# A change to a kernel

A Trainium2 kernel in Tile. Each change is traced through the code before it is run; then its result is given, and at the end why.

## The inputs

From the reference program:

~~~python
D_MODEL = 2048
BATCH = 1
SEQ = 256
DEPTH = 1
D_MIX = D_MODEL
HEAD_DIM = 64
NSA_HEADS = 16
NSA_KV_GROUPS = 2
NSA_REP = NSA_HEADS // NSA_KV_GROUPS
NSA_WIDTH = NSA_HEADS * HEAD_DIM
KV_WIDTH = NSA_KV_GROUPS * HEAD_DIM
CMP_BLOCK = 32
CMP_STRIDE = 16
CMP_HIDDEN = 256
SEL_BLOCK = 64
SEL_TOPK = 16
WINDOW = 512
Q_BLOCK = 128
FORCED_SCORE = 1.0e4
SSM_WIDTH = D_MIX - NSA_WIDTH
SSM_HEADDIM = 64
SSM_HEADS = SSM_WIDTH // SSM_HEADDIM
SSM_GROUPS = 4
SSM_REP = SSM_HEADS // SSM_GROUPS
SSM_STATE = 128
CONV_WIDTH = 4
CHUNK = 256
XBC_WIDTH = SSM_WIDTH + 2 * SSM_GROUPS * SSM_STATE
ROPE_THETA = 500000.0
ROT_DIM = HEAD_DIM // 4
N_EXPERT_GROUPS = 4
EXPERTS_PER_GROUP = 8
N_EXPERTS = N_EXPERT_GROUPS * EXPERTS_PER_GROUP
EXPERT_TOPK = 2
D_EXPERT = 512
MOE_BLOCK = 128
DEEPNORM_ALPHA = (2 * DEPTH) ** 0.25
DEEPNORM_BETA = (8 * DEPTH) ** -0.25
NORM_EPS = 1e-5
PROJ_WIDTHS = (NSA_WIDTH, 6 * KV_WIDTH, 3 * NSA_HEADS, SSM_WIDTH, XBC_WIDTH, SSM_HEADS)
~~~

The reference program's inputs, by name, type and shape:

~~~text
x: float32 [1, 256, 2048]
positions: int32 [1, 256]
w_in: float32 [1, 2048, 4928]
cmp_k_pe: float32 [1, 32, 64]
cmp_k_w1: float32 [1, 2048, 256]
cmp_k_b1: float32 [1, 256]
cmp_k_w2: float32 [1, 256, 64]
cmp_v_pe: float32 [1, 32, 64]
cmp_v_w1: float32 [1, 2048, 256]
cmp_v_b1: float32 [1, 256]
cmp_v_w2: float32 [1, 256, 64]
conv_w: float32 [1, 4, 1, 2048]
conv_b: float32 [1, 2048]
dt_bias: float32 [1, 16]
a_log: float32 [1, 16]
d_skip: float32 [1, 16]
ssm_norm_w: float32 [1, 1024]
w_out: float32 [1, 2048, 2048]
ln1_g: float32 [1, 2048]
ln1_b: float32 [1, 2048]
w_router_group: float32 [1, 2048, 4]
b_router_group: float32 [1, 4]
w_router_expert: float32 [1, 2048, 32]
b_router_expert: float32 [1, 32]
w_gate: float32 [1, 32, 2048, 512]
w_up: float32 [1, 32, 2048, 512]
w_down: float32 [1, 32, 512, 2048]
ln2_g: float32 [1, 2048]
ln2_b: float32 [1, 2048]
~~~

## The kernel

This version passes the check below. Parts that the changes do not touch are left out, as marked.

~~~python
import math
from contextlib import ExitStack
import numpy as np
import concourse.bass as bass
import concourse.tile as tile
from concourse import mybir
from concourse._compat import with_exitstack
F32 = mybir.dt.float32
F32R = mybir.dt.float32r
BF16 = mybir.dt.bfloat16
I32 = mybir.dt.int32
AF = mybir.ActivationFunctionType
OP = mybir.AluOpType
X = mybir.AxisListType.X
PSUM = bass.MemoryType.PSUM
P = 128
T = 256
D = 2048
KT = D // P
NEG = -1.0e30
ALPHA = 2.0 ** 0.25
EPS = 1e-5
TINY = float(np.finfo(np.float32).tiny)
INV_FREQ = (np.float32(500000.0) ** (-np.arange(0, 16, 2, dtype=np.float32) / np.float32(16))).astype(np.float32)
# ... lines 25 to 27 left out
MAGIC = 12582912.0
NE = 32
CAP = 64
FE = 512
NBLK = 7
RAW = (0, 1, 2, 3)
SPLIT = ((4, 5), (6, 7), (8, 9))
XT_HI, XT_LO = (10, 11), (12, 13)
QS = (14, 15)
KS = 16
YN_HI, YN_LO = 17, 18
XBC = (19, 20)
XTOK = (19, 20)
EARLY, CMP = 16, 19
CW1 = ((14, 15), (17, 18))
KHL, QHL = 20, (17, 20)
DXS, U2, ZS = 14, 15, 16
YS_HI, YS_LO = 10, 11
ACC = (12, 13)
HP = (17, 18)
RT = 19
XGS = 19
RING = (20, 14, 16, 15, 21, 22, 0, 1, 2, 3, 8, 9, 4, 5, 6, 7, 10, 11)
OVER = (4, 5, 6, 7)
def bcast_rows(ap, n=P):
    return bass.AP(tensor=ap.tensor, offset=ap.offset, ap=[[0, n]] + [list(d) for d in ap.ap])
@with_exitstack
def block_kernel(ctx: ExitStack, tc: tile.TileContext, I: dict, out: bass.AP):
    nc = tc.nc
    pe, dve, act, pool = nc.tensor, nc.vector, nc.scalar, nc.gpsimd
    consts = ctx.enter_context(tc.tile_pool(name="consts", bufs=1))
    big = ctx.enter_context(tc.tile_pool(name="big", bufs=1))
    ps = ctx.enter_context(tc.tile_pool(name="ps", bufs=1, space=PSUM))
    ctx.enter_context(tc.manual_schedule())
    BANKS = {"acc": 3, "s": 2, "t": 2, "o": 1}
    def bank(tag, name, dt=F32):
        return ps.tile([P, 512], dt, name=name, tag=tag, bufs=BANKS[tag])
    extra = {}
    def slot(i, name, dt=F32):
        if i > 20:
            return extra[0].tile([P, 2048], dt, name=name, tag=f"s{i}")
        return big.tile([P, 2048], dt, name=name, tag=f"s{i}")
    def f(ap):
        return ap.bitcast(F32)
    w_in, w_out = I["w_in"][0], I["w_out"][0]
    x_tok = [slot(XTOK[a], f"xtok{a}") for a in range(2)]
    def load_x(c):
        for a in range(2):
            nc.sync.dma_start(x_tok[a][:, c * 512:(c + 1) * 512], I["x"][0][a * P:(a + 1) * P, c * 512:(c + 1) * 512])
    early = slot(EARLY, "early")
    w_gd = early[:, :KT * 64].rearrange("p (k c) -> p k c", c=64)
    ident = consts.tile([P, P], F32, name="ident")
# ... lines 80 to 83 left out
    fr = fctx.enter_context(tc.tile_pool(name="front", bufs=1))
    wk = fctx.enter_context(tc.tile_pool(name="fwork", bufs=2))
# ... lines 86 to 89 left out
    pos_i = fr.tile([P, 2], I32, name="pos_i")
    nc.scalar.dma_start(pos_i, I["positions"][0].rearrange("(a p) -> p a", p=P))
    posc_i = fr.tile([16, 1], I32, name="posc_i")
# ... lines 93 to 95 left out
    dtb = fr.tile([P, 16], F32, name="dtb")
    nega = fr.tile([P, 16], F32, name="nega")
    dsk = fr.tile([P, 16], F32, name="dsk")
    cw2v = fr.tile([P, 2, 64], F32, name="cw2v")
    off, at = {}, 0
    for n, r in rows:
        off[n] = at
        at += r
    def load_gd(c):
        r = slice(512 * c, 512 * (c + 1))
        nc.sync.dma_start(w_gd[:, 4 * c:4 * c + 4, 0:48], w_in[r, 1792:1840].rearrange("(k p) c -> p k c", p=P))
        nc.sync.dma_start(w_gd[:, 4 * c:4 * c + 4, 48:64], w_in[r, 4912:4928].rearrange("(k p) c -> p k c", p=P))
    def load_small():
        for n, r in rows:
            a = I[n]
            nc.sync.dma_start(prm[off[n]:off[n] + r, :], bass.AP(tensor=a.tensor, offset=a.offset, ap=[[P, r], [1, P]]))
        for j, n in enumerate(("ln1_g", "ln1_b")):
            nc.gpsimd.dma_start(prm2[16 * j:16 * j + 16, :], I[n][0].rearrange("(k p) -> k p", p=P))
        nc.gpsimd.dma_start(dtb, bcast_rows(I["dt_bias"][0]))
        nc.gpsimd.dma_start(nega, bcast_rows(I["a_log"][0]))
        nc.gpsimd.dma_start(dsk, bcast_rows(I["d_skip"][0]))
        nc.gpsimd.dma_start(cw2v, I["cmp_v_w2"][0].rearrange("(k p) c -> p k c", p=P))
        nc.gpsimd.dma_start(ln1[:, 0], I["ln1_g"][0].rearrange("(p k) -> p k", p=P))
        nc.gpsimd.dma_start(ln1[:, 1], I["ln1_b"][0].rearrange("(p k) -> p k", p=P))
    identb = fr.tile([P, P], BF16, name="identb")
    identr = fr.tile([P, P], F32R, name="identr")
    maskb = fr.tile([P, P], BF16, name="maskb")
    dve.memset(maskb, 0.0)
    pool.affine_select(maskb, maskb, pattern=[[-1, P]], compare_op=OP.is_ge, fill=NEG, base=0,
                       channel_multiplier=1)
    sel = fr.tile([P, 2, 64], F32, name="sel")
    dve.memset(sel, 1.0)
    for j in range(2):
        pool.affine_select(sel[:, j], sel[:, j], pattern=[[-2, 64]], compare_op=OP.is_equal, fill=0.0, base=-j,
                           channel_multiplier=1)
    tri = fr.tile([P, T], F32, name="tri")
    dve.memset(tri, 1.0)
    pool.affine_select(tri, tri, pattern=[[1, T]], compare_op=OP.is_ge, fill=0.0, base=0,
                       channel_multiplier=-1)
    cm01 = fr.tile([P, 2, 16], F32, name="cm01")
    dve.memset(cm01, 1.0)
    pool.affine_select(cm01, cm01, pattern=[[P, 2], [-16, 16]], compare_op=OP.is_ge, fill=0.0, base=-31,
                       channel_multiplier=1)
    blockm = fr.tile([P, 8], F32, name="blockm")
    dve.memset(blockm, 1.0)
    pool.affine_select(blockm, blockm, pattern=[[-16, 8]], compare_op=OP.is_ge, fill=0.0, base=0,
                       channel_multiplier=1)
    pool.affine_select(blockm, blockm, pattern=[[16, 8]], compare_op=OP.is_ge, fill=0.0, base=15,
                       channel_multiplier=-1)
    oh2 = early[:64, 1408:1440].rearrange("p (j c) -> p j c", j=2)
    dve.memset(oh2, 1.0)
    for j in range(2):
        pool.affine_select(oh2[:, j], oh2[:, j], pattern=[[-1, 16]], compare_op=OP.is_equal, fill=0.0, base=-32 * j,
                           channel_multiplier=1)
    psel2 = early[:, 1280:1408].rearrange("p (j v c) -> p j v c", j=2, v=2)
    dve.memset(psel2, 1.0)
    for j in range(2):
        pool.affine_select(psel2[:, j], psel2[:, j], pattern=[[-64, 2], [-1, 32]], compare_op=OP.is_equal, fill=0.0,
                           base=-32 * j, channel_multiplier=1)
    psel = fr.tile([P, 2, 32], F32, name="psel")
    dve.tensor_add(psel, psel2[:, 0], psel2[:, 1])
    ones = consts.tile([P, P], F32, name="ones")
    dve.memset(ones, 1.0)
    onesb = consts.tile([P, P], BF16, name="onesb")
    dve.memset(onesb, 1.0)
    strictb = consts.tile([P, P], BF16, name="strictb")
    dve.memset(strictb, 1.0)
    pool.affine_select(strictb, strictb, pattern=[[1, P]], compare_op=OP.is_gt, fill=0.0, base=0,
                       channel_multiplier=-1)
    epsc = consts.tile([P, 1], F32, name="epsc")
    dve.memset(epsc, EPS)
    slots = consts.tile([P, P], F32, name="slots")
    pool.iota(slots, pattern=[[1, P]], base=1, channel_multiplier=0, allow_small_or_imprecise_dtypes=True)
    desc = consts.tile([P, NE], F32, name="desc")
    pool.iota(desc, pattern=[[-1, NE]], base=NE, channel_multiplier=0, allow_small_or_imprecise_dtypes=True)
    bi = consts.tile([P, 8], F32, name="bi")
    pool.iota(bi, pattern=[[1, 8]], base=0, channel_multiplier=0, allow_small_or_imprecise_dtypes=True)
    ln1 = consts.tile([P, 2, KT], F32, name="ln1")
    dve.tensor_copy(identb, ident)
    dve.tensor_copy(identr, ident)
    cmneg = fr.tile([P, 2, 16], F32, name="cmneg")
    dve.tensor_scalar(cmneg, cm01, -1.0, -NEG, op0=OP.add, op1=OP.mult)
    ohr = fr.tile([64, 16], F32R, name="ohr")
    dve.tensor_add(ohr, oh2[:, 0], oh2[:, 1])
# ... lines 180 to 183 left out
    NP = len(pieces)
    raws, splits = {}, {}
    def load(i):
        if i >= NP:
            return
        n, c0, w, k4 = pieces[i]
        src = w_out if n[0] == "o" else w_in
        cols = 256 if n == "a" else 512
        t = slot(RAW[i % 4], f"raw{i}").rearrange("p (k c) -> p k c", k=4)[:, :, :cols]
        nc.sync.dma_start(t, src[k4 * 512:(k4 + 1) * 512, c0:c0 + cols].rearrange("(k p) c -> p k c", p=P))
        raws[i] = t
    def split(i):
        if i >= NP:
            return
        n, c0, w, k4 = pieces[i]
        hi = slot(SPLIT[i % 3][0], "w_hi", F32R).rearrange("p (k c) -> p k c", k=4)
        lo = slot(SPLIT[i % 3][1], "w_lo", F32R).rearrange("p (k c) -> p k c", k=4)
        parts = [(slice(0, 512), raws[i])]
        if n == "a":
            parts = [(slice(0, 256), raws[i]), (slice(256, 320), w_gd[:, 4 * k4:4 * k4 + 4])]
        for s, raw in parts:
            act.copy(hi[:, :, s], raw)
            dve.tensor_tensor(lo[:, :3, s], raw[:, :3], f(hi[:, :3, s]), op=OP.subtract)
            pool.tensor_tensor(lo[:, 3:, s], raw[:, 3:], f(hi[:, 3:, s]), op=OP.subtract)
        splits[i] = hi, lo
        load(i + 4)
    for i in range(4):
        load_x(i)
        load_gd(i)
        load(i)
    xh = [slot(XT_HI[h], f"xh{h}", F32R).rearrange("p (k t) -> p k t", t=T) for h in range(2)]
    xl = [slot(XT_LO[h], f"xl{h}", F32R).rearrange("p (k t) -> p k t", t=T) for h in range(2)]
    def x_t(c):
        for a in range(2):
            pt = bank("t", "p_xt")
            for k in range(4):
                pe.transpose(pt[:, k * P:(k + 1) * P], x_tok[a][:, (4 * c + k) * P:(4 * c + k + 1) * P], ident)
            ptv = pt.rearrange("p (k t) -> p k t", k=4)
            k0 = 4 * (c % 2)
            hi = xh[c // 2][:, k0:k0 + 4, a * P:(a + 1) * P]
            act.copy(hi, ptv)
            dve.tensor_tensor(xl[c // 2][:, k0:k0 + 4, a * P:(a + 1) * P], ptv, f(hi), op=OP.subtract)
    cw1 = []
    def load_cw1():
        for kv, sl in enumerate(CW1):
            src = I["cmp_k_w1" if kv == 0 else "cmp_v_w1"][0].rearrange("(k p) c -> p k c", p=P)
            tl = [slot(s, "cw1").rearrange("p (k c) -> p k c", c=256) for s in sl]
            for h in range(2):
                nc.sync.dma_start(tl[h], src[:, 8 * h:8 * h + 8])
            cw1.append(tl)
    pcol = fr.tile([P, 156], F32, name="pcol")
    cs = fr.tile([P, 2, 2, 8], F32, name="cs")
    csc = fr.tile([16, 1, 2, 8], F32, name="csc")
    def params():
        p_prm = bank("t", "p_prm")
        pe.transpose(p_prm[:, :124], prm, ident[:124, :124])
        pe.transpose(p_prm[:, 124:156], prm2, ident[:32, :32])
        dve.tensor_copy(pcol, p_prm[:, :156])
    def rope_table(tab, pos, n, cols, name):
        pf = fr.tile([n, cols, 1], F32, name=name + "_pf")
        dve.tensor_copy(pf[:, :, 0], pos)
        ang = fr.tile([n, cols, 2, 8], F32, name=name + "_ang")
        for j in range(8):
            dve.tensor_scalar(ang[:, :, :, j], pf.to_broadcast([n, cols, 2]), float(INV_FREQ[j]), None, op0=OP.mult)
        k = fr.tile([n, cols, 2, 8], F32, name=name + "_k")
        dve.tensor_scalar(k[:, :, 0], ang[:, :, 0], 1.0 / (2 * math.pi), 0.25, op0=OP.mult, op1=OP.add)
        dve.tensor_scalar(k[:, :, 1], ang[:, :, 1], 1.0 / (2 * math.pi), None, op0=OP.mult)
        dve.tensor_scalar(k, k, MAGIC, None, op0=OP.add)
        dve.tensor_scalar(k, k, -MAGIC, None, op0=OP.add)
        kf = k.rearrange("p a b c -> p (a b c)")
        af = ang.rearrange("p a b c -> p (a b c)")
        for c in (TWO_PI_1, TWO_PI_2, TWO_PI_3):
            dve.scalar_tensor_tensor(af, kf, -c, af, op0=OP.mult, op1=OP.add)
        dve.tensor_scalar(ang[:, :, 0], ang[:, :, 0], math.pi / 2, None, op0=OP.add)
        dve.tensor_scalar(ang, ang, 3.1415925, -3.1415925, op0=OP.min, op1=OP.max)
        act.activation(tab, ang, AF.Sin)
    def rope(dst, src, cos, sin, tmp):
        x1, x2 = src[..., 0:8], src[..., 8:16]
        dve.tensor_mul(tmp[..., 0:8], x2, sin)
        dve.tensor_mul(tmp[..., 8:16], x1, sin)
        dve.tensor_mul(dst[..., 0:8], x1, cos)
        dve.tensor_mul(dst[..., 8:16], x2, cos)
        dve.tensor_sub(dst[..., 0:8], dst[..., 0:8], tmp[..., 0:8])
        dve.tensor_add(dst[..., 8:16], dst[..., 8:16], tmp[..., 8:16])
    pacc = {}
    yh, yl = {}, {}
    def xk(tl, kt):
        return tl[kt // 8][:, kt % 8]
    def mm(i):
        n, c0, w, k4 = pieces[i]
        hi, lo = splits.pop(i)
        out_proj = n[0] == "o"
        first = k4 % 2 == 0 if out_proj else k4 == 0
        last = k4 % 2 == 1 if out_proj else k4 == 3
        if first:
            pacc[n] = [bank("acc", "p_acc") for _ in range(2)]
        pb = pacc[n]
        if n[0] in "xz":
            for j in range(4):
                dst = pb[j // 2][:, (j % 2) * T:(j % 2 + 1) * T]
                s = slice(j * P, (j + 1) * P)
                for k in range(4):
                    kt = 4 * k4 + k
                    pe.matmul(dst, hi[:, k, s], xk(xh, kt), start=(first and k == 0 and j % 2 == 0), stop=False,
                              skip_group_check=True)
                    pe.matmul(dst, hi[:, k, s], xk(xl, kt), start=False, stop=False, skip_group_check=True)
                    pe.matmul(dst, lo[:, k, s], xk(xh, kt), start=False, stop=(last and k == 3),
                              skip_group_check=True)
        else:
            for a in range(2):
                if a:
                    for fn, args in mid.get(i, []):
                        fn(*args)
                s = slice(a * P, (a + 1) * P)
                dst = pb[a][:, :w]
                for k in range(4):
                    kt = 4 * k4 + k
                    if out_proj:
                        h = n[1]
                        th, tl = yh[h][:, kt % 8, s], yl[h][:, kt % 8, s]
                    else:
                        th, tl = xk(xh, kt)[:, s], xk(xl, kt)[:, s]
                    pe.matmul(dst, th, hi[:, k, :w], start=(first and k == 0), stop=False)
                    pe.matmul(dst, tl, hi[:, k, :w], start=False, stop=False)
                    pe.matmul(dst, th, lo[:, k, :w], start=False, stop=(last and k == 3))
        if last:
            evac(n)
    cmp_ = {}
    gates = fr.tile([P, 2, 16, 3], F32, name="gates")
    dt = fr.tile([P, 2, 16], F32, name="dt")
    v_sb = fr.tile([P, 2, 2, P], F32, name="v_sb")
    khl, qhl = {}, {}
    xbc = {}
    zs_ = {}
    acc = {}
    stats = {}
    def evac(n):
        pb = pacc.pop(n)
        if n == "a":
            cmp_[0] = slot(CMP, "cmp")
            nc.gpsimd.dma_start(cmp_[0][:, 1920:2048].rearrange("p (k c) -> p k c", k=2),
                                I["cmp_k_w2"][0].rearrange("(k p) c -> p k c", p=P))
            kvtok = cmp_[0][:, :512].rearrange("p (a c) -> p a c", a=2)
            for a in range(2):
                act.copy(kvtok[:, a], pb[a][:, 0:256])
                dve.tensor_copy(gates[:, a], pb[a][:, 256:304].rearrange("p (h c) -> p h c", c=3))
                dve.tensor_add(dt[:, a], pb[a][:, 304:320], dtb)
        elif n == "kv":
            for a in range(2):
                p = pb[a].rearrange("p (y v c) -> p y v c", y=2, v=2)
                pk = p[:, :, 0, :].rearrange("p y (g d) -> p y g d", g=2)
                if a == 0:
                    kht = slot(KHL, "khl", F32R).rearrange("p (a u j v d) -> p a u j v d", a=2, u=2, j=4, v=2)
                kr = wk.tile([P, 2, 2, 64], F32, name="kr", tag="w2")
                act.copy(kr, pk)
                dve.tensor_copy(v_sb[:, a], p[:, :, 1, :])
                tmp = wk.tile([P, 2, 2, 16], F32, name="krt", tag="qrt")
# ... lines 341 to 345 left out
                act.copy(kh[:, 0], k4)
                dve.tensor_tensor(kh[:, 1], k4, f(kh[:, 0]), op=OP.subtract)
                khl[a] = kh
        elif n[0] == "q":
            for a in range(2):
                p = pb[a].rearrange("p (h d) -> p h d", d=64)
                if a == 0:
                    qht = slot(QHL[int(n[1])], "qhl", F32R).rearrange("p (a h u d) -> p a h u d", a=2, h=8, u=2)
                qr = wk.tile([P, 8, 64], F32, name="qr", tag="w2")
                act.activation(qr, p, AF.Copy, scale=0.125)
                tmp = wk.tile([P, 8, 16], F32, name="qrt")
                src = wk.tile([P, 8, 16], F32, name="qrs")
                dve.tensor_scalar(src, p[:, :, 0:16], 0.125, None, op0=OP.mult)
                rope(qr, src, cs[:, a, 0:1, :].to_broadcast([P, 8, 8]), cs[:, a, 1:2, :].to_broadcast([P, 8, 8]), tmp)
                qh = qht[:, a]
                act.copy(qh[:, :, 0], qr)
                dve.tensor_tensor(qh[:, :, 1], qr, f(qh[:, :, 0]), op=OP.subtract)
                qhl[n, a] = qh
        elif n[0] == "x":
            q4 = int(n[1])
            if q4 % 2 == 0:
                xbc[q4 // 2] = slot(XBC[q4 // 2], f"xbc{q4 // 2}").rearrange("p (c t) -> p c t", t=T)
            cw0, cb0 = off["conv_w"], off["conv_b"]
            col = lambda r, ct: pcol[:, r + ct:r + ct + 1]
            for b in range(2):
                cts = [4 * q4 + 2 * b + j for j in range(2)]
                src = [pb[b][:, j * T:(j + 1) * T] for j in range(2)]
                dst = [xbc[q4 // 2][:, ct % 8] for ct in cts]
                for j in range(2):
                    act.activation(dst[j], src[j], AF.Identity, scale=col(cw0 + 48, cts[j]), bias=col(cb0, cts[j]))
                for s in (1, 2, 3):
                    for j in range(2):
                        dve.scalar_tensor_tensor(dst[j][:, s:], src[j][:, :T - s], col(cw0 + 16 * (3 - s), cts[j]),
                                                 dst[j][:, s:], op0=OP.mult, op1=OP.add)
        elif n[0] == "z":
            if n == "z0":
                zs_[0] = slot(ZS, "zs").rearrange("p (c t) -> p c t", t=T)
            z0 = 4 * int(n[1])
            for j in range(2):
                act.copy(zs_[0][:, z0 + 2 * j:z0 + 2 * j + 2], pb[j].rearrange("p (c t) -> p c t", t=T))
        else:
            c = int(n[2])
            s = slice(c * 512, (c + 1) * 512)
            for a in range(2):
                if n[1] == "0":
                    dve.scalar_tensor_tensor(acc[a][:, s], acc[a][:, s], ALPHA, pb[a], op0=OP.mult, op1=OP.add)
                else:
                    dve.tensor_add(acc[a][:, s], acc[a][:, s], pb[a])
                    dve.bn_stats(stats[a][:, c], acc[a][:, s])
    dta = fr.tile([P, 2, 16], F32, name="dta")
    nacs = fr.tile([P, 2, 16], F32, name="nacs")
    acr = fr.tile([64, T], F32R, name="acr")
    def gates_dt():
        gf = gates.rearrange("p a h c -> p (a h c)")
        act.activation(gf, gf, AF.Exp, scale=-1.0)
        dve.tensor_scalar(gf, gf, 1.0, None, op0=OP.add)
        dve.reciprocal(gf, gf)
        dneg = fr.tile([P, 2, 16], F32, name="dneg")
        dve.tensor_scalar(dneg, dt, -1.0, None, op0=OP.mult)
        dve.tensor_tensor(dneg, dneg, dt, op=OP.min)
        act.activation(dneg, dneg, AF.Exp)
        act.activation(dneg, dneg, AF.Ln, bias=1.0)
        dve.tensor_scalar(dt, dt, 0.0, None, op0=OP.max)
        dve.tensor_add(dt, dt, dneg)
# ... lines 410 to 413 left out
    def decay_sums():
# ... lines 415 to 423 left out
        zero = wk.tile([64, T], F32, name="zero", tag="w1")
        dve.memset(zero, 0.0)
        dve.tensor_copy(acr, zero)
        act.copy(acr[0:16], pat)
        dve.tensor_tensor(acr[32:48], pat, f(acr[0:16]), op=OP.subtract)
    kb, hidT = {}, {}
    kcr = fr.tile([P, 2, 2, 16], F32R, name="kcr")
    def cmp_blocks(kv):
# ... lines 432 to 441 left out
        dve.memset(kb[kv], 0.0)
        pe0 = off["cmp_k_pe" if kv == 0 else "cmp_v_pe"]
        for g in range(2):
            for hf in range(2):
                src = pc[:, g].rearrange("p (c i) -> p i c", i=8)[:, :, hf:hf + 15]
                dve.tensor_tensor(kb[kv][:, 8 * hf:8 * hf + 8, g, 0:15], src,
                                  pcol[:, pe0 + 8 * hf:pe0 + 8 * hf + 8, None].to_broadcast([P, 8, 15]), op=OP.add)
    def cmp_hidden():
        ph = bank("t", "p_hid")[:, :256]
        for i in range(8):
            for kv in range(2):
                for j in range(2):
                    q = 32 * (2 * kv + j)
                    pe.matmul(ph[q:q + 32], kb[kv][:, 2 * i + j].rearrange("p g c -> p (g c)"),
                              cw1[kv][i // 4][:, (2 * i + j) % 8], start=(i == 0), stop=(i == 7),
                              skip_group_check=True)
        hs = wk.tile([P, 256], F32, name="hs", tag="w1")
        act.copy(hs, ph)
        cmp_[1] = hs
    def cmp_gelu():
# ... lines 462 to 466 left out
        for kv in range(2):
            b0 = off["cmp_k_b1" if kv == 0 else "cmp_v_b1"]
            ht = fr.tile([P, 2, 2, 16], F32, name=f"hidT{kv}")
            for m in range(2):
                act.activation(ht[:, m].rearrange("p g c -> p (g c)"), pt[:, 64 * m + 32 * kv:64 * m + 32 * kv + 32],
                               AF.Gelu_apprx_tanh, bias=pcol[:, b0 + m:b0 + m + 1])
            dve.memset(ht[:, :, :, 15:16], 0.0)
            hidT[kv] = ht
    def cmp_keys():
# ... lines 476 to 482 left out
        tmpc = fr.tile([16, 2, 16], F32, name="kct")
# ... lines 484 to 486 left out
        cmp_[2] = kc2
    def cmp_keys_t():
        kc2 = cmp_[2]
        pkt = bank("t", "p_kct")[:, :32].rearrange("p (g c) -> p g c", g=2)
        for g in range(2):
            pe.transpose(pkt[:, g], kc2[:, g].rearrange("p u d -> p (u d)"), ident[:16, :16])
        dve.tensor_copy(kcr[:, :, 0], pkt)
        dve.tensor_tensor(kcr[:, :, 1], pkt, f(kcr[:, :, 0]), op=OP.subtract)
    vcb, pcT = {}, {}
    def cmp_values_rep(g):
        vcb["rep"] = wk.tile([P, 2, 8, 16], F32, name="rep", tag="w1")
        dve.tensor_copy(vcb["rep"], hidT[1][:, :, g, None, :].to_broadcast([P, 2, 8, 16]))
    def cmp_values(g):
        rep = vcb.pop("rep")
        vcb[g] = fr.tile([P, 8, 64], F32, name="vcb")
        pvc = bank("t", "p_vc")[:, :64]
        for m in range(2):
            pe.matmul(pvc, rep[:, m].rearrange("p r c -> p (r c)"), cw2v[:, m], start=(m == 0), stop=(m == 1))
        dve.tensor_tensor(vcb[g], pvc[:, None, :].to_broadcast([P, 8, 64]),
                          blockm[:, :, None].to_broadcast([P, 8, 64]), op=OP.mult)
    ks_ = {}
    qs = {}
    def keys_t(a):
        if a == 0:
            ks_[0] = slot(KS, "kst", F32R).rearrange("p (h y g t) -> p h y g t", h=2, y=2, g=2)
        for h in range(2):
            pt = bank("t", "p_kt", F32R)
            for j in range(4):
                pe.transpose(pt[:, j * P:(j + 1) * P], khl[a][:, h, j].rearrange("p u d -> p (u d)"), identr)
            (act.copy if h else dve.tensor_copy)(
                ks_[0][:, h, :, :, a * P:(a + 1) * P], f(pt).rearrange("p (y g t) -> p y g t", y=2, g=2))
    def queries_t(half, a):
        if a == 0:
            qs[half] = slot(QS[half], f"qs{half}", F32R).rearrange("p (h t) -> p h t", t=T)
        for j in range(2):
            pt = bank("t", "p_qt", F32R)
            for h in range(4):
                pe.transpose(pt[:, h * P:(h + 1) * P], qhl[f"q{half}", a][:, 4 * j + h].rearrange("p u d -> p (u d)"),
                             identr)
            (act.copy if j else dve.tensor_copy)(
                qs[half][:, 4 * j:4 * j + 4, a * P:(a + 1) * P], f(pt).rearrange("p (h t) -> p h t", h=4))
    def cmp_scores(g):
        for a in range(2):
# ... lines 530 to 533 left out
            sc = wk.tile([P, 8, 16], F32, name="sc", bufs=4)
            dve.tensor_tensor(sc, psc[:, :, 0], cmneg[:, a, None, :].to_broadcast([P, 8, 16]), op=OP.add)
            dve.tensor_tensor(sc, sc, psc[:, :, 1], op=OP.add)
            mx = wk.tile([P, 8], F32, name="scm")
            dve.reduce_max(mx, sc, axis=X)
            dve.tensor_tensor(sc, sc, mx[:, :, None].to_broadcast([P, 8, 16]), op=OP.subtract)
            act.activation(sc, sc, AF.Exp)
            dve.tensor_tensor(sc, sc, cm01[:, a, None, :].to_broadcast([P, 8, 16]), op=OP.mult)
            sm = wk.tile([P, 8], F32, name="scs")
# ... lines 543 to 549 left out
    def cmp_probs_t(g):
        pt = bank("t", "p_pct")
        for a in range(2):
            pe.transpose(pt[:, a * P:(a + 1) * P], scs[g, a].rearrange("p h c -> p (h c)"), ident)
        pcT[g] = fr.tile([P, T], F32, name="pcT")
        act.copy(pcT[g], pt[:, :T])
    PR, PT = {}, {}
    def scores(h):
        g, hh = h // 8, h % 8
        pr = wk.tile([P, 2, 2, T], F32, name="pr")
        nm = wk.tile([P, 2, 2], F32, name="nm")
        sm = wk.tile([P, 2, 2], F32, name="sm")
        for a in (1, 0):
# ... lines 563 to 569 left out
            for y in range(2):
                act.activation(pr[:, a, y, :nk], pS[:, y, :nk], AF.Exp, bias=nm[:, a, y:y + 1],
                               accum_out=sm[:, a, y:y + 1])
        dve.reciprocal(sm, sm)
# ... lines 574 to 579 left out
    def probs_t(h):
        pr = PR.pop(h)
        PT[h] = wk.tile([P, 2, 384], F32, name="pT")
        for y in range(2):
            pt = bank("t", "p_pt")[:, :384]
            pe.transpose(pt[:, 0:P], pr[:, 0, y, 0:P], ident)
            pe.transpose(pt[:, P:2 * P], pr[:, 1, y, 0:P], ident)
            pe.transpose(pt[:, 2 * P:3 * P], pr[:, 1, y, P:2 * P], ident)
            (act.copy if y else dve.tensor_copy)(PT[h][:, y], pt)
    def heads_out(hp):
        g, hq = hp // 4, hp % 4
# ... lines 591 to 594 left out
        for y in range(2):
            for u in range(2):
                pe.matmul(po[64 * u:64 * u + 64, :], v_sb[:, 0, y, 64 * g:64 * g + 64], PT[2 * hp + u][:, y, 0:256],
                          start=(y == 0), stop=False, skip_group_check=True)
            for u in range(2):
                pe.matmul(po[64 * u:64 * u + 64, P:], v_sb[:, 1, y, 64 * g:64 * g + 64],
                          PT[2 * hp + u][:, y, 256:384], start=False, stop=False, skip_group_check=True)
        pe.matmul(po, vcb[g][:, 2 * hq:2 * hq + 2].rearrange("p h d -> p (h d)"), pcT[g], start=False, stop=True,
                  skip_group_check=True)
        act.copy(yh["0"][:, hp], po)
        dve.tensor_tensor(yl["0"][:, hp], po, f(yh["0"][:, hp]), op=OP.subtract)
    ssm = {}
    def xbc_silu():
        for h in (0, 1):
            v = xbc[h].rearrange("p c t -> p (c t)")
            act.activation(v, v, AF.Silu)
    def xs_t(j, a):
        if j == 0 and a == 0:
            ssm["dxs"] = slot(DXS, "dxs").rearrange("p (a h d) -> p a h d", a=2, d=64)
            ssm["u2"] = slot(U2, "u2").rearrange("p (c t) -> p c t", t=T)
        pt = bank("t", "p_xs")
        for i in range(4):
            pe.transpose(pt[:, i * P:(i + 1) * P], xbc[0][:, 4 * j + i, a * P:(a + 1) * P], ident)
        dve.tensor_tensor(ssm["dxs"][:, a, 8 * j:8 * j + 8], pt.rearrange("p (h d) -> p h d", d=64),
                          dt[:, a, 8 * j:8 * j + 8, None].to_broadcast([P, 8, 64]), op=OP.mult)
    def decays(i):
        g = i // 2
        if i % 2 == 0:
            pcb = bank("t", "p_cb")[:, :384]
            pe.matmul(pcb[:, :T], xbc[1][:, g, 0:P], xbc[1][:, 4 + g], start=True, stop=True)
            pe.matmul(pcb[:, T:], xbc[1][:, g, P:], xbc[1][:, 4 + g, P:], start=True, stop=True)
            cbm = wk.tile([P, 384], F32, name="cbm", tag="pT")
            dve.tensor_mul(cbm[:, :T], pcb[:, :T], tri)
            dve.tensor_mul(cbm[:, T:], pcb[:, T:], tri[:, :P])
            ssm["cbm"] = cbm
        par = bank("s", "p_ar").rearrange("p (u t) -> p u t", u=2)
        for u in range(2):
            h = 2 * i + u
            pe.matmul(par[:, u], ohr[:, h:h + 1].to_broadcast([64, P]), acr, start=True, stop=True)
        dc = wk.tile([P, 2, 384], F32, name="dc", tag="pr")
        for u in range(2):
            h = 2 * i + u
            dve.tensor_scalar(dc[:, u, :T], par[:, u], nacs[:, 0, h:h + 1], 0.0, op0=OP.subtract, op1=OP.min)
            dve.tensor_scalar(dc[:, u, T:], par[:, u, P:], nacs[:, 1, h:h + 1], 0.0, op0=OP.subtract, op1=OP.min)
        act.activation(dc, dc, AF.Exp)
        for u in range(2):
            dve.tensor_tensor(dc[:, u], dc[:, u], ssm["cbm"], op=OP.mult)
        ssm["dc", i] = dc
    def heads_y(i):
        dc, dxs, u2 = ssm.pop(("dc", i)), ssm["dxs"], ssm["u2"]
        py = bank("o", "p_y")[:, :T]
        for u in range(2):
# ... lines 647 to 650 left out
                      skip_group_check=True)
        for u in range(2):
            r = slice(64 * u, 64 * u + 64)
            dve.scalar_tensor_tensor(u2[r, i], xbc[0][r, i], dsk[r, 2 * i + u:2 * i + u + 1], py[r, :],
                                     op0=OP.mult, op1=OP.add)
    def z_silu():
        z = zs_[0].rearrange("p c t -> p (c t)")
        act.activation(z, z, AF.Silu)
        u2 = ssm["u2"].rearrange("p c t -> p (c t)")
        for j in range(4):
            s = slice(512 * j, 512 * j + 512)
            dve.tensor_mul(u2[:, s], u2[:, s], z[:, s])
    def group_norm(g):
        u2 = ssm["u2"]
        if g == 0:
            yh["1"] = slot(YS_HI, "ys_hi", F32R).rearrange("p (c t) -> p c t", t=T)
            yl["1"] = slot(YS_LO, "ys_lo", F32R).rearrange("p (c t) -> p c t", t=T)
        sq = wk.tile([P, 2, T], F32, name="sq", tag="w2")
        act.activation(sq, u2[:, 2 * g:2 * g + 2], AF.Square)
        pv = bank("t", "p_var")[:, :T]
        for n in range(2):
            pe.matmul(pv, ones, sq[:, n], start=(n == 0), stop=(n == 1))
        rs = wk.tile([P, T], F32, name="rs", tag="w1")
        act.activation(rs, pv, AF.Sqrt, scale=1.0 / 256.0, bias=epsc)
        dve.reciprocal(rs, rs)
        nw0 = off["ssm_norm_w"]
        for i in (2 * g, 2 * g + 1):
            dve.scalar_tensor_tensor(u2[:, i], u2[:, i], pcol[:, nw0 + i:nw0 + i + 1], rs, op0=OP.mult, op1=OP.mult)
            act.copy(yh["1"][:, i], u2[:, i])
            dve.tensor_tensor(yl["1"][:, i], u2[:, i], f(yh["1"][:, i]), op=OP.subtract)
    def reload_x():
        for a in range(2):
            acc[a] = slot(ACC[a], f"acc{a}")
            nc.gpsimd.dma_start(acc[a], I["x"][0][a * P:(a + 1) * P])
            stats[a] = consts.tile([P, 4, 6], F32, name=f"st{a}")
    rt = {}
    def load_router():
        t = slot(RT, "rt")
        rt["w"] = t[:, :576].rearrange("p (k c) -> p k c", c=36)
        rt["at"] = [t[:, 576 + 512 * j:1088 + 512 * j].rearrange("p (k t) -> p k t", k=4) for j in range(2)]
        rt["bw"] = t[:, 1600:1672].rearrange("p (v c) -> p v c", v=2)
        rt["cw"] = t[:, 1672:1744].rearrange("p (v c) -> p v c", v=2)
        rt["b"] = t[:, 1744:1780]
        nc.gpsimd.dma_start(rt["w"][:, :, 0:4], I["w_router_group"][0].rearrange("(k p) c -> p k c", p=P))
        nc.gpsimd.dma_start(rt["w"][:, :, 4:36], I["w_router_expert"][0].rearrange("(k p) c -> p k c", p=P))
        nc.gpsimd.dma_start(rt["b"][:, 0:4], bcast_rows(I["b_router_group"][0]))
        nc.gpsimd.dma_start(rt["b"][:, 4:36], bcast_rows(I["b_router_expert"][0]))
    def router_weights():
        tmp = slot(RT + 1, "rtt")[:, :576].rearrange("p (k c) -> p k c", c=36)
        pool.tensor_tensor(tmp, rt["w"], pcol[:, 140:156, None].to_broadcast([P, KT, 36]), op=OP.mult)
        dve.tensor_reduce(rt["bw"][:, 1], tmp.rearrange("p k c -> p c k"), axis=X, op=OP.add)
        pool.tensor_tensor(rt["w"], rt["w"], pcol[:, 124:140, None].to_broadcast([P, KT, 36]), op=OP.mult)
        dve.tensor_reduce(rt["bw"][:, 0], rt["w"].rearrange("p k c -> p c k"), axis=X, op=OP.add)
    def router_sums():
        pw = bank("t", "p_rw")[:, :72]
        pe.matmul(pw, ones, rt["bw"].rearrange("p v c -> p (v c)"), start=True, stop=True)
        dve.tensor_scalar(rt["cw"][:, 0], pw[:, :36], -1.0, None, op0=OP.mult)
        dve.tensor_tensor(rt["cw"][:, 1], pw[:, 36:], rt["b"], op=OP.add)
    def sums_t(c, a):
        pt = bank("t", "p_at")
        for k in range(4):
            pe.transpose(pt[:, k * P:(k + 1) * P], acc[a][:, c * 512 + k * P:c * 512 + (k + 1) * P], ident)
        act.copy(rt["at"][a], pt.rearrange("p (k t) -> p k t", k=4))
    def router(c, a):
        if c == 0 and a == 0:
            rt["lg"] = bank("s", "p_lg")[:, :72].rearrange("p (a c) -> p a c", a=2)
        for k in range(4):
            pe.matmul(rt["lg"][:, a], rt["at"][a][:, k], rt["w"][:, 4 * c + k],
                      start=(c == 0 and k == 0 and a == 0), stop=(c == 3 and k == 3), skip_group_check=True)
    fill, mid = {}, {}
    def at_mid(i, fn, *args):
        mid.setdefault(i, []).append((fn, args))
    def at_piece(i, fn, *args):
        fill.setdefault(i, []).append((fn, args))
    at_piece(0, x_t, 1)
    at_piece(1, x_t, 2)
    at_piece(2, x_t, 3)
    at_piece(2, load_cw1)
    at_piece(2, rope_table, cs, pos_i, P, 2, "cs")
    at_piece(3, rope_table, csc, posc_i, 16, 1, "csc")
    at_piece(3, params)
    at_piece(4, cmp_blocks, 0)
    at_piece(5, cmp_blocks, 1)
    at_piece(5, gates_dt)
    at_piece(8, cmp_hidden)
    at_piece(9, cmp_gelu)
    at_piece(9, keys_t, 0)
    at_piece(9, cmp_values_rep, 0)
    at_piece(10, cmp_keys)
    at_piece(10, cmp_values, 0)
    at_piece(11, keys_t, 1)
    at_piece(11, cmp_keys_t)
    at_piece(11, decay_sums)
    at_piece(12, queries_t, 0, 0)
    at_piece(13, queries_t, 0, 1)
    at_piece(14, cmp_scores, 0)
    at_piece(16, cmp_probs_t, 0)
    at_piece(17, queries_t, 1, 0)
    at_piece(19, queries_t, 1, 1)
    at_piece(20, cmp_scores, 1)
    at_piece(24, cmp_values_rep, 1)
    for h in range(16):
        at_piece(16 + h, probs_t, h)
        if h % 2:
            at_piece(17 + h, heads_out, h // 2)
    at_piece(25, cmp_values, 1)
    at_piece(25, cmp_probs_t, 1)
    for h in range(16):
        at_piece(14 + h, scores, h)
    at_piece(32, xbc_silu)
    for j in range(2):
        for a in range(2):
            at_piece(33 + j, xs_t, j, a)
    for i in range(8):
        at_piece(34 + i, decays, i)
        at_piece(36 + i, heads_y, i)
    at_piece(39, reload_x)
    at_piece(43, z_silu)
    for g in range(4):
        at_piece(44 + g, group_norm, g)
    at_piece(45, load_router)
    at_piece(48, router_weights)
    at_mid(50, router_sums)
    for c in range(3):
        for a in range(2):
            at_mid(50 + 2 * c, sums_t, c, a)
            at_mid(51 + 2 * c, router, c, a)
    wgate, wup, wdown = I["w_gate"][0], I["w_up"][0], I["w_down"][0]
    items = []
    for pr in range(NE // 2):
        for nm, src in (("g", wgate), ("u", wup)):
            items += [(nm, src, 2 * pr + u, q) for q in range(4) for u in range(2)]
        items += [("d", wdown, 2 * pr + u, c) for c in range(4) for u in range(2)]
    items += [("row", "ln2_g"), ("row", "ln2_b")]
    ring = {"next": 0, "tiles": {}}
    def ring_load(n=1):
        for i in range(ring["next"], min(ring["next"] + n, len(items))):
            it = items[i]
            t = slot(RING[i % len(RING)], "w" + it[0])
            if it[0] == "row":
                nc.sync.dma_start(t, bcast_rows(I[it[1]][0]))
                ring["tiles"][it] = t
                continue
            nm, src, e, q = it
            if nm == "d":
                t = t.rearrange("p (f d) -> p f d", f=4)
                nc.sync.dma_start(t, src[e].rearrange("(p f) d -> p f d", p=P)[:, :, q * 512:(q + 1) * 512])
            else:
                nc.sync.dma_start(t, src[e].rearrange("(p q k) f -> p q (k f)", p=P, q=4)[:, q])
                t = t.rearrange("p (k f) -> p k f", f=FE)
            ring["tiles"][nm, e, q] = t
# ... lines 802 to 806 left out
    for i in range(NP):
        split(i + 2)
        mm(i)
        for fn, args in fill.get(i, []):
            fn(*args)
        if i == 50:
            fctx.close()
            extra[0] = ctx.enter_context(tc.tile_pool(name="extra", bufs=1))
            mo = ctx.enter_context(tc.tile_pool(name="moe", bufs=1))
            mw = ctx.enter_context(tc.tile_pool(name="mwork", bufs=1))
            gb1 = mo.tile([8, 512], F32, name="gb1")
# ... lines 818 to 825 left out
    def norm_stats(a, st):
        mv = mo.tile([P, 2], F32, name=f"mv{a}")
        dve.bn_aggr(mv, st)
        rstd = mo.tile([P, 1], F32, name=f"rstd{a}")
        act.activation(rstd, mv[:, 1:2], AF.Sqrt, bias=epsc)
        dve.reciprocal(rstd, rstd)
        return mv, rstd
    lg = mo.tile([P, 2, 36], F32, name="lg")
    ms = [norm_stats(0, stats[0])]
    for a in range(2):
        sums_t(3, a)
    for a in range(2):
        router(3, a)
    hv = [hpm[a].rearrange("p k q -> p q k") for a in range(2)]
    av = [acc[a].rearrange("p (q k) -> p q k", k=KT) for a in range(2)]
    ms.append(norm_stats(1, stats[1]))
    for a in range(2):
        mv, rstd = ms[a]
        dve.scalar_tensor_tensor(lg[:, a], rt["cw"][:, 0], mv[:, 0:1], rt["lg"][:, a], op0=OP.mult, op1=OP.add)
    for a in range(2):
        mv, rstd = ms[a]
        dve.scalar_tensor_tensor(lg[:, a], lg[:, a], rstd, rt["cw"][:, 1], op0=OP.mult, op1=OP.add)
    for a in range(2):
        mv, rstd = ms[a]
        nmr = mo.tile([P, 1], F32, name=f"nmr{a}")
        dve.scalar_tensor_tensor(nmr, mv[:, 0:1], -1.0, rstd, op0=OP.mult, op1=OP.mult)
        ms[a] += (nmr,)
    for c in range(4):
        for a in range(2):
            mv, rstd, nmr = ms[a]
            act.activation(hv[a][:, :, 4 * c:4 * c + 4], av[a][:, :, 4 * c:4 * c + 4], AF.Identity, scale=rstd, bias=nmr)
    RES = {}
    def res_rows(j, tag="acc"):
        RES[j] = bank(tag, "p_row")
        pe.matmul(RES[j], ident[:8, j:j + 1].to_broadcast([8, P]), gb1, start=True, stop=True)
    def residual(j):
        p = RES.pop(j)
        c = j % 4
        for a in range(2):
            s = slice(512 * c, 512 * c + 512)
            if j < 4:
                dve.tensor_tensor(acc[a][:, s].rearrange("p (q k) -> p q k", k=KT),
                                  hpm[a].rearrange("p k q -> p q k")[:, 32 * c:32 * c + 32],
                                  p.rearrange("p (q k) -> p q k", k=KT), op=OP.mult)
            else:
                dve.tensor_tensor(acc[a][:, s], acc[a][:, s], p, op=OP.add)
    for j in range(2):
        res_rows(j)
    def small_t(name, shape, dt_=F32):
        return mo.tile([P] + list(shape), dt_, name=name)
# ... lines 876 to 908 left out
    R = small_t("R", [2, NE])
    dve.scalar_tensor_tensor(R, prk[:, 0:2], 1.0, Mb, op0=OP.add, op1=OP.mult)
    SEL, SW = {}, {}
    def one_hots(pr):
        S = mw.tile([P, 2, P], F32, name="S", bufs=2)
        for a in range(2):
            for u in range(2):
                dve.tensor_scalar(S[:, a, 64 * u:64 * u + 64], slots[:, :CAP], R[:, a, 2 * pr + u:2 * pr + u + 1], None,
                                  op0=OP.is_equal)
        SEL[pr] = S
    def gather(dst, S, c):
        pg = bank("t", "p_g")
        for k in range(4):
# ... lines 922 to 931 left out
    def weights_t(pr):
        S = SEL.pop(pr)
        for a in range(2):
            for u in range(2):
                s = slice(64 * u, 64 * u + 64)
                dve.tensor_scalar(S[:, a, s], S[:, a, s], wt[:, a, 2 * pr + u:2 * pr + u + 1], None, op0=OP.mult)
        pt = bank("o", "p_sw")[:, :T]
        for a in range(2):
            pe.transpose(pt[:, a * P:(a + 1) * P], S[:, a], ident)
        swT = mw.tile([P, T], F32, name="swT")
        act.copy(swT, pt)
        SW[pr] = swT
    def combine(swT, ys, c, fin=None):
        s = slice(c * 512, (c + 1) * 512)
        for a in range(2):
            pc = bank("acc", "p_co")
            pe.matmul(pc, swT[:, a * P:(a + 1) * P], ys, start=True, stop=True)
            dve.tensor_add(acc[a][:, s], acc[a][:, s], pc)
            if fin:
                dve.bn_stats(fin[a][:, c], acc[a][:, s])
# ... lines 952 to 1001 left out
        dve.tensor_scalar(base, base, float(P), float(CAP), op0=OP.mult, op1=OP.add)
    st2 = {a: mo.tile([P, 4, 6], F32, name=f"st2{a}") for a in range(2)}
# ... lines 1004 to 1008 left out
    LASTP = NE // 2 - 1
# ... lines 1010 to 1015 left out
    for pr in range(NE // 2):
# ... lines 1017 to 1031 left out
        am = mw.tile([P, FE], F32, name="am")
# ... lines 1033 to 1043 left out
        aT = mw.tile([P, 4, P], F32, name="aT")
# ... lines 1045 to 1047 left out
        for c in range(4):
# ... lines 1049 to 1055 left out
            ys = mw.tile([P, 512], F32, name="ys", bufs=2)
# ... lines 1057 to 1066 left out
    with tc.For_i(0, nblk, 1) as b:
        e = nc.values_load(tabi[0:1, bass.ds(b, 1)], engines=[mybir.EngineType.SP], min_val=0, max_val=NE - 1)
        indb = ov.tile([P, NE], F32, name="indb")
        dve.tensor_copy(indb, ind[:, bass.ds(b, 1), :].rearrange("p o e -> p (o e)"))
        baseb = ov.tile([P, 1], F32, name="baseb")
        dve.tensor_copy(baseb, base[:, bass.ds(b, 1)])
        S = ov.tile([P, 2, P], F32, name="oS", tag="S", bufs=2)
        rs = ov.tile([P, 2, 2], F32, name="ors")
        for a in range(2):
            t1 = ov.tile([P, NE], F32, name="ot1")
# ... lines 1077 to 1090 left out
        swT = ov.tile([P, T], F32, name="oswT", tag="swT")
# ... lines 1092 to 1094 left out
        for src, pp in ((wgate, pg), (wup, pu)):
# ... lines 1096 to 1103 left out
        am = ov.tile([P, FE], F32, name="oam", tag="am")
# ... lines 1105 to 1109 left out
        aT = ov.tile([P, 4, P], F32, name="oaT", tag="aT")
        act.copy(aT, pt.rearrange("p (q s) -> p q s", q=4))
        for c in range(4):
# ... lines 1113 to 1118 left out
            ys = ov.tile([P, 512], F32, name="oys", tag="ys", bufs=2)
# ... lines 1120 to 1123 left out
    for a in range(2):
        mv, rstd = ms[a]
        nm2 = mo.tile([P, 1], F32, name=f"nm2{a}")
# ... lines 1127 to 1133 left out
_INS = ['x', 'positions', 'w_in', 'cmp_k_pe', 'cmp_k_w1', 'cmp_k_b1', 'cmp_k_w2', 'cmp_v_pe', 'cmp_v_w1',
# ... lines 1135 to 1137 left out
def kernel(**inputs):
# ... lines 1139 to 1142 left out
    for name in _INS:
        a = np.ascontiguousarray(inputs[name])
        arrays["in_" + name] = a
        aps[name] = nc.dram_tensor("in_" + name, a.shape, mybir.dt.from_np(a.dtype), kind="ExternalInput").ap()
    out = nc.dram_tensor("out", (1, T, D), F32, kind="ExternalOutput").ap()
# ... lines 1148 to 1152 left out
~~~

## The check

Each version is built for the chip and then run in the instruction-level simulator with its race detector on. The run must end, and the outputs must be finite and agree with the reference within bounds. A version can fail by a data race, a semaphore race, a deadlock, NaN or inf, wrong values, a read of memory that it has not written, or a refusal by the build. The simulator fills memory that was never written with NaN and refuses most reads of bytes that still belong to an earlier tile. Tile gives a tile its slot at its first write; tiles of one tag take their slots in the order in which the code first writes them, while other ready work may be reordered; a deadlock over slots is found when the kernel is built.

## Change 1, to the kernel above

~~~diff
--- before.py
+++ after.py
@@ -203,8 +203,9 @@
             parts = [(slice(0, 256), raws[i]), (slice(256, 320), w_gd[:, 4 * k4:4 * k4 + 4])]
         for s, raw in parts:
             act.copy(hi[:, :, s], raw)
-            dve.tensor_tensor(lo[:, :3, s], raw[:, :3], f(hi[:, :3, s]), op=OP.subtract)
-            pool.tensor_tensor(lo[:, 3:, s], raw[:, 3:], f(hi[:, 3:, s]), op=OP.subtract)
+            nd = 3 if i < 8 else 2
+            dve.tensor_tensor(lo[:, :nd, s], raw[:, :nd], f(hi[:, :nd, s]), op=OP.subtract)
+            pool.tensor_tensor(lo[:, nd:, s], raw[:, nd:], f(hi[:, nd:, s]), op=OP.subtract)
         splits[i] = hi, lo
         load(i + 4)
     for i in range(4):
@@ -280,6 +281,9 @@
         pb = pacc[n]
         if n[0] in "xz":
             for j in range(4):
+                if j == 2:
+                    for fn, args in mid.get(i, []):
+                        fn(*args)
                 dst = pb[j // 2][:, (j % 2) * T:(j % 2 + 1) * T]
                 s = slice(j * P, (j + 1) * P)
                 for k in range(4):
@@ -317,6 +321,18 @@
     zs_ = {}
     acc = {}
     stats = {}
+    def conv(q4, b, p):
+        cw0, cb0 = off["conv_w"], off["conv_b"]
+        col = lambda r, ct: pcol[:, r + ct:r + ct + 1]
+        cts = [4 * q4 + 2 * b + j for j in range(2)]
+        src = [p[:, j * T:(j + 1) * T] for j in range(2)]
+        dst = [xbc[q4 // 2][:, ct % 8] for ct in cts]
+        for j in range(2):
+            act.activation(dst[j], src[j], AF.Identity, scale=col(cw0 + 48, cts[j]), bias=col(cb0, cts[j]))
+        for s in (1, 2, 3):
+            for j in range(2):
+                dve.scalar_tensor_tensor(dst[j][:, s:], src[j][:, :T - s], col(cw0 + 16 * (3 - s), cts[j]),
+                                         dst[j][:, s:], op0=OP.mult, op1=OP.add)
     def evac(n):
         pb = pacc.pop(n)
         if n == "a":
@@ -365,18 +381,8 @@
             q4 = int(n[1])
             if q4 % 2 == 0:
                 xbc[q4 // 2] = slot(XBC[q4 // 2], f"xbc{q4 // 2}").rearrange("p (c t) -> p c t", t=T)
-            cw0, cb0 = off["conv_w"], off["conv_b"]
-            col = lambda r, ct: pcol[:, r + ct:r + ct + 1]
-            for b in range(2):
-                cts = [4 * q4 + 2 * b + j for j in range(2)]
-                src = [pb[b][:, j * T:(j + 1) * T] for j in range(2)]
-                dst = [xbc[q4 // 2][:, ct % 8] for ct in cts]
-                for j in range(2):
-                    act.activation(dst[j], src[j], AF.Identity, scale=col(cw0 + 48, cts[j]), bias=col(cb0, cts[j]))
-                for s in (1, 2, 3):
-                    for j in range(2):
-                        dve.scalar_tensor_tensor(dst[j][:, s:], src[j][:, :T - s], col(cw0 + 16 * (3 - s), cts[j]),
-                                                 dst[j][:, s:], op0=OP.mult, op1=OP.add)
+            conv(q4, 0, pb[0])
+            at_mid(17 + 4 * q4 + 3, conv, q4, 1, pb[1])
         elif n[0] == "z":
             if n == "z0":
                 zs_[0] = slot(ZS, "zs").rearrange("p (c t) -> p c t", t=T)
@@ -604,10 +610,9 @@
         act.copy(yh["0"][:, hp], po)
         dve.tensor_tensor(yl["0"][:, hp], po, f(yh["0"][:, hp]), op=OP.subtract)
     ssm = {}
-    def xbc_silu():
-        for h in (0, 1):
-            v = xbc[h].rearrange("p c t -> p (c t)")
-            act.activation(v, v, AF.Silu)
+    def xbc_silu(h):
+        v = xbc[h].rearrange("p c t -> p (c t)")
+        act.activation(v, v, AF.Silu)
     def xs_t(j, a):
         if j == 0 and a == 0:
             ssm["dxs"] = slot(DXS, "dxs").rearrange("p (a h d) -> p a h d", a=2, d=64)
@@ -660,18 +665,24 @@
         for j in range(4):
             s = slice(512 * j, 512 * j + 512)
             dve.tensor_mul(u2[:, s], u2[:, s], z[:, s])
-    def group_norm(g):
+    def norm_squares(g):
         u2 = ssm["u2"]
         if g == 0:
             yh["1"] = slot(YS_HI, "ys_hi", F32R).rearrange("p (c t) -> p c t", t=T)
             yl["1"] = slot(YS_LO, "ys_lo", F32R).rearrange("p (c t) -> p c t", t=T)
-        sq = wk.tile([P, 2, T], F32, name="sq", tag="w2")
-        act.activation(sq, u2[:, 2 * g:2 * g + 2], AF.Square)
+        ssm["sq", g] = wk.tile([P, 2, T], F32, name="sq", tag="w2")
+        act.activation(ssm["sq", g], u2[:, 2 * g:2 * g + 2], AF.Square)
+    def norm_var(g):
+        sq = ssm.pop(("sq", g))
         pv = bank("t", "p_var")[:, :T]
         for n in range(2):
             pe.matmul(pv, ones, sq[:, n], start=(n == 0), stop=(n == 1))
         rs = wk.tile([P, T], F32, name="rs", tag="w1")
         act.activation(rs, pv, AF.Sqrt, scale=1.0 / 256.0, bias=epsc)
+        ssm["rs", g] = rs
+    def group_norm(g):
+        u2 = ssm["u2"]
+        rs = ssm.pop(("rs", g))
         dve.reciprocal(rs, rs)
         nw0 = off["ssm_norm_w"]
         for i in (2 * g, 2 * g + 1):
@@ -732,32 +743,33 @@
     at_piece(4, cmp_blocks, 0)
     at_piece(5, cmp_blocks, 1)
     at_piece(5, gates_dt)
-    at_piece(8, cmp_hidden)
-    at_piece(9, cmp_gelu)
+    at_mid(9, cmp_hidden)
     at_piece(9, keys_t, 0)
-    at_piece(9, cmp_values_rep, 0)
-    at_piece(10, cmp_keys)
-    at_piece(10, cmp_values, 0)
-    at_piece(11, keys_t, 1)
-    at_piece(11, cmp_keys_t)
-    at_piece(11, decay_sums)
+    at_mid(10, cmp_gelu)
+    at_piece(10, keys_t, 1)
+    at_piece(10, cmp_values_rep, 0)
+    at_mid(11, cmp_keys)
+    at_mid(12, decay_sums)
+    at_mid(12, cmp_values, 0)
     at_piece(12, queries_t, 0, 0)
-    at_piece(13, queries_t, 0, 1)
-    at_piece(14, cmp_scores, 0)
-    at_piece(16, cmp_probs_t, 0)
+    at_mid(13, cmp_keys_t)
+    at_mid(13, queries_t, 0, 1)
+    at_mid(14, cmp_scores, 0)
     at_piece(17, queries_t, 1, 0)
+    at_mid(18, cmp_probs_t, 0)
     at_piece(19, queries_t, 1, 1)
-    at_piece(20, cmp_scores, 1)
-    at_piece(24, cmp_values_rep, 1)
+    at_mid(21, cmp_scores, 1)
+    at_mid(24, cmp_values_rep, 1)
+    at_mid(25, cmp_values, 1)
+    at_mid(26, cmp_probs_t, 1)
     for h in range(16):
         at_piece(16 + h, probs_t, h)
         if h % 2:
             at_piece(17 + h, heads_out, h // 2)
-    at_piece(25, cmp_values, 1)
-    at_piece(25, cmp_probs_t, 1)
     for h in range(16):
         at_piece(14 + h, scores, h)
-    at_piece(32, xbc_silu)
+    at_mid(32, xbc_silu, 0)
+    at_mid(33, xbc_silu, 1)
     for j in range(2):
         for a in range(2):
             at_piece(33 + j, xs_t, j, a)
@@ -767,14 +779,17 @@
     at_piece(39, reload_x)
     at_piece(43, z_silu)
     for g in range(4):
-        at_piece(44 + g, group_norm, g)
+        at_piece(43 + g, norm_squares, g)
+        at_mid(45 + g if g < 3 else 47, norm_var, g)
+        at_piece(45 + g if g < 3 else 47, group_norm, g)
     at_piece(45, load_router)
     at_piece(48, router_weights)
     at_mid(50, router_sums)
     for c in range(3):
         for a in range(2):
-            at_mid(50 + 2 * c, sums_t, c, a)
-            at_mid(51 + 2 * c, router, c, a)
+            at_piece(50 + 2 * c, sums_t, c, a)
+        for a in range(2):
+            at_mid(52 + 2 * c if c < 2 else 55, router, c, a)
     wgate, wup, wdown = I["w_gate"][0], I["w_up"][0], I["w_down"][0]
     items = []
     for pr in range(NE // 2):
~~~

### Trace

1. Hunks in order.
 - `split`: the DVE/Pool boundary of `lo` becomes `nd`, 3 for i<8 and 2 after.
 - `mm`: pieces named x or z now run `mid[i]` at j==2.
 - `conv(q4, b, p)` is new. `evac` runs half 0 at once and registers half 1 at `17+4*q4+3`, which touches the `acc` banks and slots 19/20.
 - `xbc_silu` takes h.
 - `group_norm` splits into `norm_squares` (tag w2), `norm_var` (bank t, tag w1) and `group_norm`.
 - Schedule: cmp/keys/queries/decay calls move. Silu moves to mid 32/33, norm steps to 43..47, and `sums_t`/`router` to pieces 50..55.

2. Piece numbering. The list is left out, but four k4 pieces per projection name and the old calls fit: a 0-3, kv 4-7, q0 8-11, q1 12-15, x0..x3 16-31, z 32-39, o0 40-47, o1 48-55. Old `xbc_silu` at 32 and `sums_t` for c=0 at 50 agree with this.

3. `split`. For i=8, DVE writes `lo[:, :2, s]` and Pool writes `lo[:, 2:, s]`. Together they cover k=0..3 without overlap. All operands are SBUF, so Pool is legal. For n=="a" (i 0..3), nd is 3 as before.

4. Does the late half of `conv` still find its bank? Name the three `acc` banks A, B, C, with x0 in A (pb[0]) and B (pb[1]).
 - At piece 19, `conv(0,0,A)` runs and `at_mid(20, conv, 0, 1, B)` is registered before mm(20).
 - mm(20) takes C for its j=0,1, runs conv on B, then writes A at j=2,3. A was released by conv half 0.
 - x2 takes B and C, both read by then. x3 takes A and B. z0 takes C, and then A at j=2, after conv on B.
 - No first write waits on a read placed later in the order. PE and the readers touch different banks, and Tile adds the waits.

5. Are all conv results present before they are read?
 - `mid[32]` holds `xbc_silu(0)` first, because it was registered earlier, then `conv(3,1)`. Silu(0) needs xbc[0]: q4=0 half 1 ran at 20, and q4=1 half 1 at 24.
 - `xbc_silu(1)` runs at mid 33, after `conv(3,1)` at 32.
 - `xs_t` starts at fill 33 and `decays(0)` at fill 34, both after the matching silu. The name `xbc[q4 // 2]` is set at evac, before half 1.
 - conv reads `pcol` and PSUM: one PSUM tensor input each, fp32.

6. Does slot 19 or 20 get taken early? xbc[0] takes slot 19 at piece 19, after `cmp` (last read by `cmp_keys_t`, now mid 13). xbc[1] takes slot 20 at 27, after qhl q1, last read in `queries_t(1,1)` at fill 19. qhl q1 takes 20 at 15, after khl, last read by `keys_t(1)` at fill 10. Order holds.

7. Compression chain.
 - `cmp_hidden` at mid 9 reads cw1 in slots 14, 15, 17, 18. Slot 17 is retaken by qhl q0 at 11, and slot 14 at fill 12.
 - gelu at mid 10 precedes `cmp_values_rep(0)` at fill 10 and `cmp_keys` at mid 11. `cmp_keys_t` at mid 13 sets kcr.
 - `queries_t(0,0)` at fill 12 and `(0,1)` at mid 13 precede `cmp_scores(0)` at mid 14 and `scores(0)` at fill 14. Both `keys_t` calls are done at fill 10.

8. Tag w1 has 2 buffers. Can `decay_sums` now block on `rep`? The first writes are hs (9), rep (fill 10), zero (mid 12), and then `cmp_values(0)` reads rep. With only the printed tiles, zero takes hs's buffer, freed by gelu at mid 10, while rep keeps the other. A second w1 tile in the missing lines of `decay_sums`, or kc2 under this tag, would make zero wait on rep, whose reader comes later on PE. Those lines are left out; nothing printed shows such a tile, and printed `tmpc` lives in `fr`.

9. Group 1 buffers. `heads_out(3)` is fill 24 and is the last reader of vcb[0] and pcT[0]. `cmp_values(1)` is mid 25 and `cmp_probs_t(1)` mid 26; `heads_out(4)` is fill 26. Single-buffer tags vcb and pcT therefore turn over in order. `rep` for g=1 is written at mid 24 and read at mid 25. `cmp_probs_t(0)` at mid 18 precedes `heads_out(0)` at fill 18, and piece 18 is an x piece whose new hook runs it. `cmp_scores(1)` at 21 uses the third and fourth `sc` buffers of 4.

10. Norm chain, run by hand.
 - Fill 43: `heads_y(7)`, `z_silu`, sq0. Fill 44: sq1.
 - Mid 45: var0 writes rs0. Fill 45: `group_norm(0)`, then sq2 in sq0's buffer.
 - Mid 46: rs1. Fill 46: `group_norm(1)`, sq3 in sq1's buffer.
 - Mid 47: rs2, rs3 take the buffers freed by norms 0 and 1. Fill 47: norms 2 and 3.
 - Two w2 and two w1 buffers suffice. `yh["1"]` is complete before mm(48) reads it. u2 rows 6,7 are squared at 46 before being scaled at 47.
 - Slots 10/11 were last read by z at 39. Slot 14 is still released at 47.

11. Router. `rt["at"][a]` is one area per a. sums(0) fill 50, router(0) mid 52, sums(1) fill 52, router(1) mid 54, sums(2) fill 54, router(2) mid 55, then sums(3) and router(3) in the tail. No copy overwrites unread data. acc columns are ready at 49, 51, 53. The first matmul is still c=0,a=0,k=0 with `start`. The Trainium skill's PSUM page says that clears the bank's bits, so the a=1 columns overwrite first and then add. `fctx.close()` follows fill 50, and the later router steps use only `rt`, acc, ident and PSUM. `router_weights`, which needs pcol, is at 48.

12. Mid hooks inside open accumulation. The calls at j==2 use tags t or s, or only read an older acc bank, so no `start` falls in the bank being accumulated. The t banks in each printed call are read within that call.

13. Weighing. Every traced name has its writer first, and no printed tag is overcommitted. The riskiest new access is `conv` half 1 reading the old pb[1] during the next piece; the hook before j=2, with the third acc bank, closes it. The remaining doubt is a hidden w1 tile around `decay_sums`. The forecast is a pass.

Verdict before the run: it passes the check (chance of passing: 84 in 100).

### Result

The version passed the check.

## Why change 1 passed

A near version read memory that it had not written, or went out of bounds:

~~~text
RuntimeError: Attempt to read data for sbuf tensor ys_hi_3648 (id: 337) accessed memory that's potentially conflicting with
  - xh0_162 (line 69, id: 38)
~~~

From that version to this one:

~~~diff
--- before.py
+++ after.py
@@ -780,7 +780,7 @@
     at_piece(43, z_silu)
     for g in range(4):
-        at_mid(44 + g, norm_squares, g)
-        at_mid(45 + g, norm_var, g)
-        at_mid(46 + g, group_norm, g)
+        at_piece(43 + g, norm_squares, g)
+        at_mid(45 + g if g < 3 else 47, norm_var, g)
+        at_piece(45 + g if g < 3 else 47, group_norm, g)
     at_piece(45, load_router)
     at_piece(48, router_weights)
~~~

The tightest new placement is the split norm chain. In `mm`, the `mid` calls of an output piece run only once `a` is 1, after all `a == 0` matmuls of that piece. Taking the second-half output pieces as 48 to 55 (the `pieces` list is left out), `mm(49)` at `a == 0` already reads `yh["1"]` chunks 4 to 7.

In the near version `at_mid(46 + g, group_norm, g)` put group 3 at mid 49. Its writes to chunks 6 and 7 then came after those reads. Slot 10 is both `YS_HI` and `XT_HI[0]`, so the unwritten part of `ys_hi` still held `xh0`, the very pair the message names. The exact chunk and piece are likely, since the message does not give them.

Here `at_piece(45 + g if g < 3 else 47, group_norm, g)` runs groups 0 to 3 at fills 45, 46, 47, 47, so all eight chunks are written before `mm(48)`. Squares for groups 0 to 3 come at fills 43 to 46 and variances at mids 45, 46, 47, 47, so each input precedes its reader.

The deciding rule comes from the code (where `mid` runs inside `mm`) and from the checker's message on bytes of an earlier tile.

On a chip. No chip run of this version is shown, and a pass in the simulator leaves that open.

The trace in hindsight. The forecast was right. Step 10 decided it: "`yh["1"]` is complete before mm(48) reads it", with fills 45, 46, 47, 47 recounting correctly. One statement in it is false: "Slot 14 is still released at 47". Slot 14 is `DXS`, last read by `heads_y(7)` at fill 43; the buffer in use until 47 is `u2`, slot 15. The bank rotation of step 4 recounts correctly. Step 2 inferred the piece numbers from a left-out list. Step 8 left open a hidden `w1` tile in `decay_sums`; the build and the pass settle that no slot deadlock arises there.

To carry over. When producers are moved between a hook inside a piece and the end of a piece, check the last producer against the first half of the consuming piece, which runs before the hook.
